# A change to a kernel

A Trainium2 kernel in raw Bass. Each change is traced through the code before it is run; then its result is given, and at the end why.

## The inputs

From the reference program:

~~~python
D_MODEL = 1024
BATCH = 1
SEQ = 256
DEPTH = 2
GRID_W = 64
CTX_LEN = 256
HEAD_DIM = 64
ATTN_WIDTH = D_MODEL // 2
N_Q_HEADS = ATTN_WIDTH // HEAD_DIM
N_KV_HEADS = 2
Q_GROUP = N_Q_HEADS // N_KV_HEADS
KV_WIDTH = N_KV_HEADS * HEAD_DIM
ATTN_SCALE = HEAD_DIM ** -0.5
Q_BLOCK = 128
ROPE_THETA = 10000.0
POOL_WINDOWS = (2, 4, 8, 16)
POOL_WIDTH = D_MODEL - ATTN_WIDTH
POOL_GROUP_DIM = POOL_WIDTH // len(POOL_WINDOWS)
IN_A_WIDTH = ATTN_WIDTH + 2 * KV_WIDTH + POOL_WIDTH
OUT_A_WIDTH = ATTN_WIDTH + POOL_WIDTH
CHUNK = 128
GMLP_WIDTH = D_MODEL
GMLP_GROUPS = 8
GMLP_GROUP_DIM = GMLP_WIDTH // GMLP_GROUPS
D_FF = 2816
N_MOD = 9
EPS = 1e-6
N_EVEN = (DEPTH + 1) // 2
N_ODD = DEPTH // 2
CHUNK_2 = 64
ROPE_BASE = 10000.0
RET_HEADS = 4
RET_DIM = 128
RET_VDIM = 128
ATT_HEADS = 8
ATT_DIM = 64
ATT_LEFT_CHUNKS = 8
REL_CLIP = 128
REL_SIZE = CHUNK_2 - 1 + REL_CLIP + 1
SB_HEADS = 16
SB_DIM = 64
SB_BLOCK = 128
N_EXPERTS = 16
N_GROUPS = 4
TOP_K = 2
D_EXPERT = 512
def setup_inputs(seed=0):
    out = dict(first_inputs(seed))
    for name, value in second_inputs(seed + 1).items():
        if name != "x":
            out[name + "_2"] = value
    return out
def setup_inputs(seed=0):
    import zlib
    import numpy as np
    out = dict(_drawn_inputs(seed))
    spreads = {}
    factors = {'qk_norm_g': 5.309,
     'norm1_g_2': 4.371,
     'att_q_norm_g_2': 5.34,
     'att_k_norm_g_2': 7.848,
     'att_rel_bias_2': 3.883}
    for name, (base, spread) in spreads.items():
        noise = np.random.default_rng([zlib.crc32(name.encode()), seed]).standard_normal(out[name].shape)
        drawn = base * np.exp(spread * noise) if base else spread * noise
        out[name] = __import__('jax').numpy.asarray(drawn.astype(out[name].dtype))
    for name, factor in factors.items():
        out[name] = (out[name] * factor).astype(out[name].dtype)
    return out
~~~

## The kernel

This version passes the check below. Parts that the changes do not touch are left out, as marked.

~~~python
from contextlib import ExitStack
import numpy as np
import concourse.bass as bass
from concourse import mybir
ALU = mybir.AluOpType
ACT = mybir.ActivationFunctionType
AX = mybir.AxisListType
F32 = mybir.dt.float32
F32R = mybir.dt.float32r
P = 128
D = 1024
KT = D // P
S = 256
TT = S // P
FF = 2816
FT = FF // P
GRID_W = 64
THETA = 10000.0
# ... lines 19 to 25 left out
UW = KT * 2 * P
CAP = 96
# ... lines 28 to 34 left out
SLOTS = 4
BANK = 512
SIGMOID, SQRT, EXP_LN, GELU, SILU = 2, 3, 6, 11, 18
# ... lines 38 to 48 left out
FFN_UNITS = [("up", i) for i in range(4)]
# ... lines 50 to 53 left out
Y_BANK = ((4, 0), (4, 1), (5, 0), (5, 1), (6, 0), (6, 1), (7, 0), (2, 0))
# ... lines 55 to 87 left out
)
UNIT0 = {}
_u = 0
# ... lines 91 to 96 stand in the diff
O_FIRST = {"q": 0, "k": 4, "v": 8}
O_SCORES = (4, 6, 8, 10, 14, 15, 18, 19)
O_SUMS = tuple(n + 3 for n in O_SCORES)
O_OUT = (10, 12, 20, 21, 22, 23, 24, 25)
O_STEPS = 27
LIN0 = {"a_in": 0, "a_out": 5, "c_in": 9, "c_out": 17, "e_in": 21, "e_out": 35, "o_in": 39, "o_out": 51}
HEAD0 = {"a": 0, "e": 3, "r": 7}
ROT0 = {"a": 0, "e": 3}
HEAD_NORMS = {"a": (3, 4), "e": (4, 4), "r": (2, 0)}
ROT_BANK_A = (2, 3, 0)
LIN_TILE0 = {"a_in": 0, "c_in": 6, "e_in": 14, "o_in": 28}
UPDATES = {"load": 0, "down0": 16, "a_out": 24, "down1": 32, "down2": 40, "c_out": 48, "down3": 56, "e_out": 64,
           "moe0": 72, "o_out": 80, "moe1": 88}
SPLIT0, _u = {}, 0
# ... lines 111 to 113 left out
    SPLIT0[_name] = _u
# ... lines 115 to 130 left out
TAB, _c = {}, 0
for _name, _n in _TABS:
    TAB[_name] = slice(_c, _c + _n)
    _c += _n
NTABS = _c
NORMS = ((2 * S, 0, 0, 1, 0, "load"), (2 * S, 0, 3, 4, 1, "down0"), (S, 0, 6, 7, 2, "a_out"),
# ... lines 137 to 173 left out
    inv = THETA ** (-np.arange(0, 32, 2) / 32.0)
# ... lines 175 to 177 left out
    inv = THETA ** (-np.arange(0, P, 2) / float(P))
# ... lines 179 to 189 left out
    decay = np.stack([np.where(seen, g ** d, 0.0) * P ** -0.5 for g in gamma])
# ... lines 191 to 194 left out
    before = np.concatenate([strict, np.ones((P, P)), strict], 1)
# ... lines 196 to 203 left out
    def wait(self):
        self.eng.wait_ge(self.sem, self.n)
# ... lines 206 to 219 left out
def wait(eng, sem, value):
    if not isinstance(value, int) or value > 0:
        eng.wait_ge(sem, value)
def row(ap, i):
    return ap[:, bass.ds(i, 1), :].rearrange("p a n -> p (a n)")
def program(nc, x_in, cols_in, tabs_in, pool_w_in, w_sp_in, b_sp_in, router_in, router_b_in, rel_in,
            mod_w, mod_dual, mod_rows, up_w, down_w, lin_w, moe_w, ext_dram, out):
    with ExitStack() as ctx:
# ... lines 228 to 231 left out
        def rounded(name, at, shape):
            return nc.alloc_sbuf_tensor_at(name, shape, F32R, offset=at)
        ring_at = -(-nc.sbuf_base // 32) * 32
        ring = sb("ring", [P, SLOTS, FT * P])
# ... lines 236 to 245 left out
        SG_at = -(-nc.sbuf_base // 32) * 32
        SG = sb("SG", [P, 4, BANK])
        CAT_at = -(-nc.sbuf_base // 32) * 32
        CAT = sb("CAT", [P, KT, S])
        CB_at = -(-nc.sbuf_base // 32) * 32
        CB = sb("CB", [P, NE, S])
        cols = sb("cols", [P, NCOLS])
        tabs_at = -(-nc.sbuf_base // 32) * 32
# ... lines 254 to 256 left out
        w_sp = sb("w_sp", [P, 8, P])
        b_sp_at = -(-nc.sbuf_base // 32) * 32
        b_sp = sb("b_sp", [P, 8, P])
# ... lines 260 to 267 left out
        roots = sb("roots", [P, 2, 2 * S])
# ... lines 269 to 271 left out
        small = sb("small", [P, 64])
        eps = sb("eps", [P, 1])
        work = sb("work", [P, 24, 32])
        combT = rs[0:NE, 0:S]
        PS = ctx.enter_context(nc.psum_tensor("PS", [P, 8, BANK], F32))
        full = [sem(f"weights_full{s}") for s in range(SLOTS)]
        moe_full = [sem(f"moe_full{s}") for s in range(MOE_SLOTS)]
        unit_done = sem("unit_done")
# ... lines 280 to 284 left out
        ld_first, ld_rest, ld_ext, bias_masked = sem("ld_first"), sem("ld_rest"), sem("ld_ext"), sem("bias_masked")
# ... lines 286 to 294 left out
        lin_ready = sem("lin_ready")
        hsq_ready, hms_psum, hn_ready = (
            sem(n) for n in ("hsq_ready", "hms_psum", "hn_ready"))
        rot_psum, rot_ready = sem("rot_psum"), sem("rot_ready")
        pool_psum, pool_ready, poolw_psum = sem("pool_psum"), sem("pool_ready"), sem("poolw_psum")
        at_biased = sem("at_biased")
        at_scores, at_max, at_exp, at_probs, at_tpsum, at_tready, at_out, at_kept = (
            sem(n) for n in ("at_scores", "at_max", "at_exp", "at_probs", "at_tpsum", "at_tready",
                             "at_out", "at_kept"))
        cat_ready = sem("cat_ready")
        v_sums, v_ready, sv_psum = sem("v_sums"), sem("v_ready"), sem("sv_psum")
        v_squared, v_summed = sem("v_squared"), sem("v_summed")
        re_scores, re_decayed, re_out, re_kept = (
            sem(n) for n in ("re_scores", "re_decayed", "re_out", "re_kept"))
# ... lines 309 to 313 left out
        w_high, w_low = sem("w_high"), sem("w_low")
# ... lines 315 to 323 left out
        hr_ready = sem("hr_ready")
# ... lines 325 to 327 left out
        def tab(name):
            return tabs[:, TAB[name]]
        def col(name):
            return cols[:, COL[name]]
# ... lines 332 to 334 left out
        def landed(u):
            return 16 * ((u - (6 * NE if u >= UNIT0["o_in"] else 0)) // SLOTS + 1)
# ... lines 337 to 352 left out
        IN_HIGH = [rounded(f"IN_HIGH{i}", G_at + (7168 + UW * i) * 4, [P, UW])[:, :] for i in range(2)]
        def by_tile(ap):
            return ap.rearrange("p (k c) -> p k c", k=KT)
# ... lines 356 to 361 stand in the diff
            v = g_flat[:, at:at + n]
            if len(shape) == 1:
                return v
            if len(shape) == 2:
                return v.rearrange("p (a b) -> p a b", a=shape[0])
            return v.rearrange("p (a b c) -> p a b c", a=shape[0], b=shape[1])
        A_QK, A_SQ, A_R = scratch(0, 1536), scratch(1536, 1536), scratch(3072, 1536)
        A_V, A_P, A_POOLED = scratch(4608, 4, P), scratch(5120, TT, 512), scratch(6144, 4, S)
        PROBS, PT = scratch(7168, 6, 512), scratch(10240, 2, 512)
        C_U, C_V, C_T = scratch(0, 8, S), scratch(2048, TT, D), scratch(4096, 8, S)
# ... lines 372 to 379 stand in the diff
        def at_width(which, t):
            return 4 * P if which == "a" else (t + 1) * P
        def at_col(what, s, n=1):
            first = {"top": 40, "neg": 46, "sum": 52, "inv": 58}[what] + s % 6
            return small[:, first:first + n]
# ... lines 385 to 419 left out
        at = 2 * KT * WIDE
# ... lines 421 to 432 left out
        PLACE_W = small[:, 26:28]
# ... lines 434 to 464 left out
        def _(sp):
            def load(u, g, turns, count, width, src):
                if isinstance(count, int) and UNIT0["o_in"] <= count - 1 < UNIT0["o_in"] + SLOTS:
                    count = UNIT0["moe0"] + SLOTS + 1 + O_IN_TAKES[u % SLOTS]
                wait(sp, unit_done, count - SLOTS)
                dst = ring[:, u % SLOTS, 0:width]
                if len(src.shape) == 3:
                    dst = dst.rearrange("p (d n) -> p d n", d=src.shape[1])
                sp.dma_start(dst, src).then_inc(full[u % SLOTS], 16)
            def source(w, i):
                return w[bass.ds(i, 1)].rearrange("a p n -> p (a n)")
            def stream(name, n, w, first, width=UW, peel=0):
                u0 = UNIT0[name]
                repeat(sp, n, SLOTS, lambda g, s, i: load(u0 + s, g, 1, i + (u0 + 1), width,
                                                          source(w, i + first)), peel)
# ... lines 480 to 493 left out
            def ffn(f):
                lead, first = 2, UNIT0["ffn%d" % f if f else "up0"]
                def unit(i):
# ... lines 497 to 503 left out
                    kind, at = FFN_UNITS[i]
# ... lines 505 to 515 left out
            def moe(l):
                u0 = UNIT0[f"moe{l}"]
                for p, (e, i) in enumerate(MOE_ORDER):
                    free = u0 + p - MOE_SLOTS + 1 if p >= MOE_SLOTS else u0 - SLOTS + MOE_TAKES[moe_slot(l, p)] + 1
                    sp.wait_ge(unit_done, free)
                    sp.dma_start(moe_ring[:, moe_slot(l, p), :], moe_w[6 * (NE * l + e) + i])\
                        .then_inc(moe_full[moe_slot(l, p)], 16)
            def rest_pass(l):
# ... lines 524 to 526 left out
                with sp.If(sp.value_load(over[0:1, 0:1], min_val=0, max_val=1) > 0):
                    sp.wait_ge(unit_done, u0 + NE * 6)
                    def body(g, s, i):
                        wait(sp, sems["unit"], i - 3)
                        sp.dma_start(ring[:, s, 0:UW], source(moe_w, i + NE * 6 * l)).then_inc(sems[f"full{s}"], 16)
                    repeat(sp, NE * 6, SLOTS, body, peel=1)
                    sp.wait_ge(sems["unit"], NE * 6)
# ... lines 534 to 536 left out
            stream("a_out", 4, lin_w, LIN0["a_out"])
            ffn(1)
            ffn(2)
# ... lines 540 to 546 stand in the diff
            for i, (kind, c) in enumerate(O_UNITS):
                load(UNIT0["o_in"] + i, 0, 0, UNIT0["o_in"] + i + 1, UW, source(lin_w, LIN0["o_in"] + O_FIRST[kind] + c))
            stream("o_out", 4, lin_w, LIN0["o_out"])
# ... lines 550 to 557 left out
        def _(pe):
            mm, tr = pe.matmul, pe.transpose
            def arrived(u, g=0, turns=0):
                pe.wait_ge(full[u % SLOTS], g * (16 * turns) + landed(u))
            def mod_unit(i):
# ... lines 563 to 566 left out
                last.then_inc(unit_done, 1)
# ... lines 568 to 612 left out
            def mean_square(n, d):
                pe.wait_ge(sq_ready, KT * n + d + 1)
                N = NORMS[n][0]
# ... lines 616 to 752 left out
            def lead_products(name, n, bank=0):
                pairs = in_pairs(name, 0, in_high(name, 0))
                for k in range(KT):
                    (h_split if name in SPLIT0 else h_arrived)(n, k)
                    for c in range(2):
                        for j, (w, h) in enumerate(pairs):
                            last = mm(PS[:, bank, c * S:(c + 1) * S], w[:, k, c * P:(c + 1) * P], h[:, k, :],
                                      start=(k + c + j == 0), stop=(k == KT - 1 and j == len(pairs) - 1),
                                      skip_group_check=True)
                return last
            def in_products(name, i, s, dst, weights_move, at):
                pairs = in_pairs(name, i, in_high(name, i))
                for k in range(KT):
                    for j, (w, h) in enumerate(pairs):
                        a, b = (h[:, k, at], w[:, k, :]) if weights_move else (w[:, k, at], h[:, k, :])
                        last = mm(dst, a, b, start=(k + j == 0), stop=(k + j == KT + len(pairs) - 2))
                return last
# ... lines 770 to 787 left out
            def by_tokens(name, n, unit, tile):
                t0 = LIN_TILE0[name] + tile
                def body(g, s, i):
                    in_arrived(name, unit, g, s, i)
                    wait(pe, lin_ready, i + (t0 - 3))
                    for t in range(TT):
                        last = in_products(name, unit + i, s, PS[:, (tile + s) % 4, t * S:(t + 1) * S], True,
                                           slice(t * P, (t + 1) * P))
                    last.then_inc(unit_done, 1)
                repeat(pe, n, SLOTS, body)
# ... lines 798 to 820 left out
            def head_norm(which, sq, mean, chunks=None):
                n, bank = HEAD_NORMS[which]
                for c in chunks or range(n):
                    pe.wait_ge(hsq_ready, HEAD0[which] + c + 1)
                    mm(PS[:, bank + c, :], tab(mean), sq[:, c * BANK:(c + 1) * BANK], start=True, stop=True)\
                        .then_inc(hms_psum, 1)
            def rotation(src, width, rot):
                for c in range(0, width, BANK):
                    n = min(BANK, width - c)
                    mm(PS[:, c // BANK, 0:n], tab(rot), src[:, c:c + n], start=True, stop=True)\
                        .then_inc(rot_psum, 1)
            def attention(which, behind_two=None):
                first = 0 if which == "a" else 16
                for r in range(11):
# ... lines 835 to 865 left out
                    if r >= 3:
# ... lines 867 to 872 left out
                        for k in range(keys):
                            for half in range(2):
# ... lines 875 to 878 left out
                                last = mm(PS[64 * half:64 * half + 64, 6 + i % 2, t * P:(t + 1) * P], v,
                                          PT[:, half, k * P:(k + 1) * P], start=(k == 0), stop=(k == keys - 1),
                                          skip_group_check=True)
                        last.then_inc(at_out, 2)
            def mixer_a():
# ... lines 884 to 894 left out
                def turn_pairs(c):
                    at = slice(c * BANK, min((c + 1) * BANK, 5 * S))
                    pe.wait_ge(hn_ready, c + 1)
                    mm(PS[:, ROT_BANK_A[c], 0:at.stop - at.start], tab("rot_axial"), A_QK[:, at], start=True, stop=True)\
                        .then_inc(rot_psum, 1)
# ... lines 900 to 912 left out
                pe.wait_ge(lin_ready, 6)
# ... lines 914 to 921 left out
                pe.wait_ge(rot_ready, 3)
# ... lines 923 to 929 left out
                pe.wait_ge(at_kept, 4)
                out_proj("a_out", 2)
            def mixer_c():
                by_features("c_in", 4, 0, 0, 4)
                by_tokens("c_in", 4, 4, 4)
                for g in range(8):
                    if g % 4 == 0:
                        pe.wait_ge(v_ready, g // 2 + 2)
                    for t in range(TT):
                        last = mm(PS[:, 4 + g // 2, (g % 2) * S + t * P:(g % 2) * S + (t + 1) * P],
                                  C_V[:, t, g * P:(g + 1) * P], w_sp[:, g, :], start=True, stop=True)
                    if g % 2:
# ... lines 942 to 985 stand in the diff
                        pe.wait_ge(sb_z, p)
                    for cut, keys, queries in ((slice(0, S), slice(0, P), slice(0, S)), (slice(S, S + P), slice(P, S), slice(P, S))):
                        for half in range(2):
# ... lines 989 to 1001 left out
                def pair_out(p):
                    pe.wait_ge(lin_ready, t0 + O_AT["v", p // 2] + 1)
# ... lines 1004 to 1007 left out
                    for t, cut, keys in ((0, slice(0, S), slice(0, S)), (1, slice(P, S), slice(S, S + P))):
                        for half in range(2):
                            at = 128 * p + 64 * half
                            last = mm(PS[64 * half:64 * half + 64, 4 + p % 2, cut], O_V[:, t, at:at + 64], a[:, half, keys],
                                      start=(t == 0), stop=(t == 1), skip_group_check=True)
# ... lines 1013 to 1019 stand in the diff
                        pair_sums(O_SUMS.index(n))
                    if n in O_SCORES:
# ... lines 1022 to 1216 left out
                            last.then_inc(sems["unit"], 1)
# ... lines 1218 to 1227 left out
                            last.then_inc(sems["unit"], 1)
# ... lines 1229 to 1246 left out
        def _(act):
            line = Line(act, act_line)
            af = act.activation
            def load_table(number):
                act.add_instruction(mybir.InstLoadActFuncSet(name=nc.get_next_instruction_name(), ins=[], outs=[],
                                                             act_func_set_id=number))
# ... lines 1253 to 1316 left out
            def split_in(name, i):
                u = UNIT0[name] + i
                act.wait_ge(full[u % SLOTS], landed(u))
                early = i < 2 and name != "o_in"
                act.wait_ge(unit_done, u - 3 if early else max(UNIT0[name], u - 1))
                af(in_high(name, i), by_tile(ring[:, u % SLOTS, 0:UW]), ACT.Copy).then_inc(w_high, 1)
# ... lines 1323 to 1408 left out
            def attention(which):
                first = 0 if which == "a" else 16
                cat0 = 0 if which == "a" else 4
                for r in range(11):
                    if r < 8:
                        W = at_width(which, r % 2)
                        for s in (2 * r, 2 * r + 1):
# ... lines 1416 to 1419 left out
                            af(PROBS[:, s % 6, 0:W], src, ACT.Exp, scale=(0.125 if which == "a" else 1.0),
                               bias=at_col("neg", s), accum_out=at_col("sum", s)).then_inc(at_exp, 1)
                    if 2 <= r <= 9:
                        q = r - 2
                        W = at_width(which, q % 2)
# ... lines 1425 to 1433 left out
            def mixer_a():
                def square(c):
                    w = slice(c * BANK, (c + 1) * BANK)
                    act.wait_ge(lin_ready, c + 1)
                    af(A_SQ[:, w], A_QK[:, w], ACT.Square).then_inc(hsq_ready, 1)
# ... lines 1439 to 1449 left out
                for c in range(2):
                    af(A_POOLED[:, 2 * c:2 * c + 2, :], PS[:, 4 + c, :].rearrange("p (g n) -> p g n", g=2),
                       ACT.Copy).then_inc(pool_ready, 1)
                attention("a")
                out_parts(2, at_kept, 4, cat_ready, 1)
            def mixer_c():
                for t in range(4):
                    evacuate("c_in", t, t, C_U[:, 2 * t:2 * t + 2, :], func=ACT.Gelu_apprx_tanh)
                for t in range(4):
                    cut = slice(t * S, (t + 1) * S)
                    evacuate("c_in", 4 + t, 4 + t, C_V[:, :, cut], func=ACT.Gelu_apprx_tanh)
                    act.wait_ge(lin_ready, LIN_TILE0["c_in"] + 5 + t)
                    for i in range(TT):
                        last = af(C_SQ[:, i, cut], C_V[:, i, cut], ACT.Square, accum_out=small[:, 4 * i + t:4 * i + t + 1])
                    last.then_inc(v_squared, 1)
                act.wait_ge(v_summed, 1)
# ... lines 1466 to 1488 stand in the diff
                    kind, c = O_UNITS[i]
                    act.wait_ge(unit_done, UNIT0["o_in"] + i + 1)
                    src = PS[:, 6 + i % 2, :].rearrange("p (t n) -> p t n", t=2)
# ... lines 1492 to 1496 left out
                    last.then_inc(lin_ready, 1)
                def split_o(i):
                    u = UNIT0["o_in"] + i
                    act.wait_ge(full[u % SLOTS], landed(u))
                    act.wait_ge(unit_done, max(UNIT0["o_in"], u - 2))
                    af(in_high("o_in", i), by_tile(ring[:, u % SLOTS, 0:UW]), ACT.Copy).then_inc(w_high, 1)
                def softplus(p):
# ... lines 1504 to 1508 left out
                    line.wait()
                    line(af(e, e, ACT.Exp, scale=-1.0))
                    line.wait()
                    af(e, e, ACT.Ln, bias=1.0).then_inc(sb_log, 1)
                def weights(p):
                    a = o_work("z", p)
                    act.wait_ge(sb_w, p + 1)
                    af(a, a, ACT.Exp).then_inc(sb_a, 1)
                def kept(p):
                    act.wait_ge(sb_out, p + 1)
                    af(CAT[:, p, :], PS[:, 4 + p % 2, 0:S], ACT.Copy).then_inc(sb_kept, 1)
# ... lines 1520 to 1559 left out
                def outputs(e):
                    act.wait_ge(mo_tready, e0 + e + 1)
                    for n in range(2):
                        if e == NE - 1 and n == 0:
                            act.wait_ge(y_half, l + 1)
                        else:
                            act.wait_ge(unit_done, u0 + MOE_AT[e, 5] + 1)
                        af(YGH[0:CAP, n * BANK:(n + 1) * BANK], PS[0:CAP, n, :], ACT.Copy,
                           scale=PLACE_W[0:CAP, e % 2:e % 2 + 1]).then_inc(mo_yhigh, 1)
# ... lines 1569 to 1574 left out
                def turned(e):
                    act.wait_ge(mo_gtpsum, e0 + e + 1)
                    af(GXH[:, :], PS[:, 0, 0:ET * CAP], ACT.Copy).then_inc(mo_gthigh, 1)
# ... lines 1578 to 1624 left out
                            act.wait_ge(sems["unit"], e * 6 + (f + 1))
# ... lines 1626 to 1681 left out
        def _(dve):
# ... lines 1683 to 1759 left out
            def split_in(name, units):
                for i in units:
                    u = UNIT0[name] + i
                    dve.wait_ge(w_high, SPLIT0[name] + i + 1)
                    tt(by_tile(ring_low[:, u % SLOTS, 0:UW]), by_tile(ring[:, u % SLOTS, 0:UW]), in_high(name, i),
                       ALU.subtract).then_inc(w_low, 1)
# ... lines 1766 to 1852 left out
            def gate_columns(f):
                N = NORMS[FFNS[f][0]][0]
# ... lines 1855 to 1934 left out
            def attention(which, behind_two=None):
# ... lines 1936 to 1938 left out
                for r in range(9):
                    if which == "a" and r == 2:
                        behind_two()
                    if r < 8:
                        W = at_width(which, r % 2)
                        for s in (2 * r, 2 * r + 1):
                            dve.wait_ge(at_scores, first + s + 1)
                            if which == "e":
                                if s >= 6:
                                    dve.wait_ge(at_tpsum, first + s - 5)
                                c0 = P if r % 2 == 0 else 0
# ... lines 1950 to 1953 left out
                                line(dve.tensor_reduce(at_col("top", s), PS[:, s % 4, 0:W], AX.X, ALU.max))
# ... lines 1955 to 1959 left out
                    if r >= 1:
                        q = r - 1
                        W = at_width(which, q % 2)
# ... lines 1963 to 1968 left out
            def mixer_a():
# ... lines 1970 to 1973 left out
                def pooled():
# ... lines 1975 to 1978 left out
                    last.then_inc(cat_ready, 1)
                attention("a", pooled)
                add_out("a_out", 0, 5, 2)
            def mixer_c():
# ... lines 1983 to 1988 left out
                line.wait()
                for half in range(2):
                    for t in range(TT):
                        v = C_V[:, t, half * BANK:(half + 1) * BANK]
                        ts(v, v, small[:, 20 + t:21 + t], None, ALU.mult).then_inc(v_ready, 1)
                def gated(g):
                    dve.wait_ge(dve_line, line.n - (1 if g < 7 else 0))
                    last = dve.tensor_tensor(CAT[:, g, :], C_T[:, g, :], C_U[:, g, :], ALU.mult)
                    if g == 7:
                        last.then_inc(cat_ready, 1)
                for g in range(8):
# ... lines 2000 to 2004 left out
                             in1=b_sp[:, g, :].unsqueeze(1).to_broadcast([P, TT, P]), op0=ALU.mult, op1=ALU.add))
                    if g:
                        gated(g - 1)
# ... lines 2008 to 2030 stand in the diff
                    dve.wait_ge(sb_scores, p + 1)
                    if p >= 6:
# ... lines 2033 to 2035 left out
                def logs(p):
                    z, l = o_work("z", p), o_work("l", p)
                    dve.wait_ge(sb_log, p + 1)
                    stt(out=l, in0=z, scalar=0.0, in1=l, op0=ALU.max, op1=ALU.add).then_inc(sb_l, 1)
# ... lines 2040 to 2141 left out
                def outputs(e):
                    for n in range(2):
                        dve.wait_ge(mo_yhigh, 2 * (e0 + e) + n + 1)
                        w = slice(n * BANK, (n + 1) * BANK)
                        stt(out=YGL[0:CAP, w], in0=PS[0:CAP, n, :], scalar=PLACE_W[0:CAP, e % 2:e % 2 + 1],
                            in1=YGH[0:CAP, w], op0=ALU.mult, op1=ALU.subtract).then_inc(mo_y, 1)
                def gated(e, f):
                    dve.wait_ge(mo_silu, 4 * (e0 + e) + f + 1)
                    w = slice(f * P, (f + 1) * P)
                    if f == 0 and e0 + e:
                        dve.wait_ge(mo_gtpsum, e0 + e)
                    tt(GT[0:CAP, w], GATE[0:CAP, w], PS[0:CAP, 2 + f % 2, P:2 * P], ALU.mult)\
                        .then_inc(mo_g, 1)
                def turned(e):
                    dve.wait_ge(mo_gthigh, e0 + e + 1)
                    tt(GXL[:, :], PS[:, 0, 0:ET * CAP], GXH[:, :], ALU.subtract).then_inc(mo_gtready, 1)
# ... lines 2158 to 2208 left out
                            wait(dve, sems["unit"], e * 6 - 6)
# ... lines 2210 to 2240 left out
    both = np.stack([gate, up], 1).reshape(KT, P, 2, m // P, P)
# ... lines 2242 to 2297 left out
~~~

## The check

Each version is built for the chip and then run in the instruction-level simulator with its race detector on. The run must end, and the outputs must be finite and agree with the reference within bounds. A version can fail by a data race, a semaphore race, a deadlock, NaN or inf, wrong values, a read of memory that it has not written, or a refusal by the build. The simulator fills memory that was never written with NaN and refuses most reads of bytes that still belong to an earlier tile. The race detector takes semaphore waits and drains, with what follows from them, as order. Queue order serves between TensorE's matmuls and transposes, except in the row-tile case below; on another engine it does not order a compute instruction's write after an earlier compute instruction's read, whatever the distance. It also counts as data races, when nothing orders them, two engines on one PSUM bank and 32-partition quadrant, reads included; two matmuls from different row tiles of one tiling mode into one bank and quadrant; and two Pool instructions in which different Q7 cores both read or both write the same 16 partitions, the cores being counted from each operand's start partition. A wait on an engine's compute instruction covers its earlier compute instructions. Most reads of SBUF or PSUM bytes last written under another tensor's name are refused, padding included.

## Change 1, to the kernel above

~~~diff
--- before.py
+++ after.py
@@ -91,6 +91,21 @@
 for _name, _n in UNITS:
     UNIT0[_name] = _u
     _u += _n
+E_UNITS = (("aq", 0), ("ak", 0), ("aq", 1), ("ak", 1), ("av", 0), ("av", 1), ("rq", 0), ("rk", 0), ("rq", 1), ("rk", 1),
+           ("rv", 0), ("rv", 1), ("rg", 0), ("rg", 1))
+E_AT = {unit: i for i, unit in enumerate(E_UNITS)}
+E_FIRST = {"rq": 0, "rk": 2, "aq": 4, "ak": 6, "rg": 8, "rv": 10, "av": 12}
+E_COLS = {"rq": 0, "rk": 1024, "aq": 2048, "ak": 3072}
+E_BUFFER = {2: 0, 3: 1, 4: 2, 5: 0, 6: 1, 7: 2, 8: 0, 9: 1, 10: 0, 11: 1, 12: 0, 13: 1}
+E_BEFORE = {5: 2, 6: 3, 7: 4, 8: 5, 9: 6, 10: 8, 11: 9, 12: 10, 13: 11}
+E_SPLIT_AT = {2 * (i - 2) if i < 10 else 2 * (i - 1): i for i in E_BUFFER}
+E_SCORES = (7, 9, 10, 12, 13, 15, 16, 18)
+E_TURNS = tuple(n + 2 for n in E_SCORES)
+E_OUT = tuple(n + 4 for n in E_SCORES)
+E_MEANS, E_ROTATIONS = (2, 4, 6, 8), (14, 16, 18, 20)
+E_RET_SCORES, E_RET_OUT, E_RET_MEANS = (18, 20, 22, 22), (22, 24), (23, 25)
+E_RET_BANK, E_RET_OUT_BANK = (5, 5, 0, 1), (5, 2)
+E_STEPS = 28
 O_UNITS = (("q", 0), ("k", 0), ("q", 1), ("k", 1), ("v", 0), ("q", 2), ("k", 2), ("q", 3), ("k", 3), ("v", 1),
            ("v", 2), ("v", 3))
 O_AT = {unit: i for i, unit in enumerate(O_UNITS)}
@@ -356,6 +371,8 @@
         def in_high(name, i):
             if name == "o_in":
                 return by_tile(O_HIGH[i % 3])
+            if name == "e_in" and i >= 2:
+                return by_tile(E_HIGH[E_BUFFER[i]])
             return by_tile(FFN_HIGH[2 + i] if i < 2 else IN_HIGH[(i + 1) % 2])
         def scratch(at, *shape):
             n = int(np.prod(shape))
@@ -372,8 +389,16 @@
         C_SQ = CAT[:, :, :].rearrange("p a b -> p (a b)").rearrange("p (t n) -> p t n", t=TT)
         E_QK, E_G = scratch(0, 4096), scratch(4096, 1024)
         E_V = scratch(5120, TT, 1024)
-        E_T, E_R = scratch(7168, 2048), scratch(9216, 2048)
+        E_T = scratch(9728, 1024)
+        E_PROBS, E_PT = scratch(7168, 6, S), scratch(8704, 4, S)
+        w_sp_flat, b_sp_flat = (ap[:, :, :].rearrange("p a b -> p (a b)") for ap in (w_sp, b_sp))
+        E_SQ = [roots[:, i, :] for i in range(2)]
+        E_WIDE = (b_sp_flat[:, BANK:2 * BANK], w_sp_flat[:, BANK:2 * BANK])
+        E_ROT_T, E_ROT_R = w_sp_flat[:, 0:BANK], b_sp_flat[:, 0:BANK]
         BIAS = CB[:, 0:8, :]
+        E_HIGH = (rounded("E_HIGH0", CB_at + 8 * S * 4, [P, UW])[:, :],
+                  rounded("E_HIGH1", tabs_at + TAB["pool"].start * 4, [P, UW])[:, :],
+                  rounded("E_HIGH2", SG_at, [P, UW])[:, :])
         CAT_LOW = by_tile(FFN_HIGH[3])
         OUT_HIGH = [h_parts[:, 4 * i:4 * i + 4, :].rearrange("p a b -> p (a b)").rearrange("p (k c) -> p k c", k=KT)
                     for i in range(2)]
@@ -540,7 +565,8 @@
             stream("c_in", 8, lin_w, LIN0["c_in"])
             stream("c_out", 4, lin_w, LIN0["c_out"])
             ffn(3)
-            stream("e_in", 14, lin_w, LIN0["e_in"])
+            for i, (kind, c) in enumerate(E_UNITS):
+                load(UNIT0["e_in"] + i, 0, 0, UNIT0["e_in"] + i + 1, UW, source(lin_w, LIN0["e_in"] + E_FIRST[kind] + c))
             stream("e_out", 4, lin_w, LIN0["e_out"])
             moe(0)
             rest_pass(0)
@@ -942,44 +968,120 @@
                         last.then_inc(sv_psum, 1)
                 pe.wait_ge(cat_ready, 2)
                 out_proj("c_out", 5)
+            def half_unit(name, units, after, i, c):
+                bank = 6 + i % 2
+                if c == 0:
+                    pe.wait_ge(w_low, SPLIT0[name] + i + 1)
+                    if i >= 2:
+                        pe.wait_ge(lin_ready, LIN_TILE0[name] + i - 1)
+                if i == 0:
+                    last = lead_products(name, after, bank) if c == 0 else None
+                else:
+                    last = in_products(name, i, 0, PS[:, bank, c * S:(c + 1) * S], units[i][0].endswith("v"),
+                                       slice(c * P, (c + 1) * P))
+                if last is not None and (c or i == 0):
+                    last.then_inc(unit_done, 1)
             def mixer_e():
-                by_features("e_in", 10, 0, 0, 6)
-                by_tokens("e_in", 4, 10, 10)
-                pe.wait_ge(lin_ready, LIN_TILE0["e_in"] + 14)
-                rotation(E_QK, 2048, "rot_half")
-                pe.wait_ge(rot_ready, 7)
-                head_norm("e", E_T, "mean64")
-                for h in range(4):
+                t0 = LIN_TILE0["e_in"]
+                halves = (slice(0, 64), slice(64, 128))
+                def scores(r):
+                    i, t = r // 2, r % 2
+                    W, q0, k0 = at_width("e", t), 2048 + i * S + t * P, 3072 + i * S
+                    pe.wait_ge(hn_ready, HEAD0["e"] + 2 * (i // 2) + 2)
+                    for half in range(2):
+                        if r:
+                            pe.wait_ge(at_biased, 2 * r - 1 + half)
+                        mm(PS[:, half, 0:W], E_QK[halves[half], q0:q0 + P], E_QK[halves[half], k0:k0 + W], start=True,
+                           stop=True).then_inc(at_scores, 1)
+                def turns(r):
+                    for half in range(2):
+                        s = 2 * r + half
+                        pe.wait_ge(at_probs, 16 + s + 1)
+                        if r and half == 0:
+                            pe.wait_ge(at_tready, 16 + 2 * r)
+                        for k in range(r % 2 + 1):
+                            last = mm(PS[:, 2, half * S + k * P:half * S + (k + 1) * P], E_PROBS[:, s % 6, k * P:(k + 1) * P],
+                                      tab("flip"), start=True, stop=True)
+                        last.then_inc(at_tpsum, 1)
+                def outputs(r):
+                    i, t = r // 2, r % 2
+                    pe.wait_ge(lin_ready, t0 + E_AT["av", i // 2] + 1)
+                    pe.wait_ge(at_tready, 16 + 2 * r + 2)
+                    if t == 0 and i:
+                        pe.wait_ge(at_kept, 4 + i)
+                    for k in range(t + 1):
+                        for half in range(2):
+                            at = 512 + (2 * i + half) * 64
+                            last = mm(PS[halves[half], 3, t * P:(t + 1) * P], E_V[:, k, at:at + 64],
+                                      E_PT[:, 2 * (r % 2) + half, k * P:(k + 1) * P], start=(k == 0), stop=(k == t),
+                                      skip_group_check=True)
+                    last.then_inc(at_out, 2)
+                def mean_squares(c):
+                    pe.wait_ge(hsq_ready, HEAD0["e"] + c + 1)
+                    if c:
+                        pe.wait_ge(hr_ready, HEAD0["e"] + c)
+                    mm(PS[:, 4, :], tab("mean64"), E_SQ[c % 2], start=True, stop=True).then_inc(hms_psum, 1)
+                def turn_pairs(c):
+                    kind, h = E_UNITS[6 + c]
+                    at = E_COLS[kind] + h * BANK
+                    pe.wait_ge(lin_ready, t0 + 6 + c + 1)
+                    if c == 0:
+                        pe.wait_ge(hr_ready, HEAD0["e"] + 4)
+                    else:
+                        pe.wait_ge(rot_ready, ROT0["e"] + c)
+                    mm(PS[:, 4, :], tab("rot_half"), E_QK[:, at:at + BANK], start=True, stop=True).then_inc(rot_psum, 1)
+                def retention_scores(h):
+                    pe.wait_ge(rot_ready, ROT0["e"] + 2 * (h // 2) + 2)
+                    if h == 1:
+                        pe.wait_ge(re_decayed, 1)
+                    if h == 2:
+                        pe.wait_ge(at_biased, 16)
                     for t in range(TT):
-                        last = mm(PS[:, h, t * S:(t + 1) * S], E_QK[:, 1024 + h * S + t * P:1024 + h * S + (t + 1) * P],
-                                  E_QK[:, h * S:(h + 1) * S], start=True, stop=True)
+                        last = mm(PS[:, E_RET_BANK[h], t * S:(t + 1) * S],
+                                  E_QK[:, 1024 + h * S + t * P:1024 + h * S + (t + 1) * P], E_QK[:, h * S:(h + 1) * S],
+                                  start=True, stop=True)
                     last.then_inc(re_scores, 1)
-                for h in range(4):
-                    pe.wait_ge(re_decayed, h + 1)
-                    for t in range(TT):
-                        last = mm(PS[:, 4 + h // 2, (h % 2) * S:(h % 2 + 1) * S], E_V[:, t, h * P:(h + 1) * P],
-                                  SG[:, h, t * S:(t + 1) * S], start=(t == 0), stop=(t == TT - 1))
-                    last.then_inc(re_out, 1)
-                head_norm("r", E_T[:, 1024:2048], "mean128")
+                def retention_out(c):
+                    pe.wait_ge(lin_ready, t0 + E_AT["rv", c] + 1)
+                    if c:
+                        pe.wait_ge(at_tready, 32)
+                    pe.wait_ge(re_decayed, 2 * c + 2)
+                    for h in (2 * c, 2 * c + 1):
+                        for t in range(TT):
+                            last = mm(PS[:, E_RET_OUT_BANK[c], (h % 2) * S:(h % 2 + 1) * S], E_V[:, t, h * P:(h + 1) * P],
+                                      SG[:, h, t * S:(t + 1) * S], start=(t == 0), stop=(t == TT - 1))
+                        last.then_inc(re_out, 1)
+                def retention_means(c):
+                    pe.wait_ge(hsq_ready, HEAD0["r"] + c + 1)
+                    if c:
+                        pe.wait_ge(hr_ready, HEAD0["r"] + 1)
+                    else:
+                        pe.wait_ge(rot_ready, ROT0["e"] + 4)
+                    mm(PS[:, 4, :], tab("mean128"), E_SQ[c], start=True, stop=True).then_inc(hms_psum, 1)
+                for n in range(E_STEPS):
+                    half_unit("e_in", E_UNITS, 6, n // 2, n % 2)
+                    if n in E_OUT:
+                        outputs(E_OUT.index(n))
+                    if n in E_TURNS:
+                        turns(E_TURNS.index(n))
+                    if n in E_MEANS:
+                        mean_squares(E_MEANS.index(n))
+                    if n in E_ROTATIONS:
+                        turn_pairs(E_ROTATIONS.index(n))
+                    if n in E_RET_OUT:
+                        retention_out(E_RET_OUT.index(n))
+                    if n in E_RET_MEANS:
+                        retention_means(E_RET_MEANS.index(n))
+                    for h in range(4):
+                        if n == E_RET_SCORES[h]:
+                            retention_scores(h)
+                    if n in E_SCORES:
+                        scores(E_SCORES.index(n))
                 pe.wait_ge(cat_ready, 4)
-                attention("e")
                 pe.wait_ge(at_kept, 8)
                 out_proj("e_out", 7)
             def mixer_o():
                 t0 = LIN_TILE0["o_in"]
-                def half_unit(i, c):
-                    bank = 6 + i % 2
-                    if c == 0:
-                        pe.wait_ge(w_low, SPLIT0["o_in"] + i + 1)
-                        if i >= 2:
-                            pe.wait_ge(lin_ready, t0 + i - 1)
-                    if i == 0:
-                        last = lead_products("o_in", 8, bank) if c == 0 else None
-                    else:
-                        moves = O_UNITS[i][0] == "v"
-                        last = in_products("o_in", i, 0, PS[:, bank, c * S:(c + 1) * S], moves, slice(c * P, (c + 1) * P))
-                    if last is not None and (c or i == 0):
-                        last.then_inc(unit_done, 1)
                 def pair_scores(p):
                     pe.wait_ge(lin_ready, t0 + O_AT["k", p // 2] + 1)
                     if p:
@@ -1013,7 +1115,7 @@
                     last.then_inc(sb_out, 1)
                 for n in range(O_STEPS):
                     if n < 24:
-                        half_unit(n // 2, n % 2)
+                        half_unit("o_in", O_UNITS, 8, n // 2, n % 2)
                     if n in O_OUT:
                         pair_out(O_OUT.index(n))
                     if n in O_SUMS:
@@ -1466,23 +1568,91 @@
                 af(small[:, 18:20], small[:, 16:18], ACT.Sqrt, scale=1.0 / D, bias=eps[:, 0:1]).then_inc(v_sums, 1)
                 out_parts(5, cat_ready, 2)
             def mixer_e():
-                for t in range(8):
-                    evacuate("e_in", t, t, E_QK[:, t * BANK:(t + 1) * BANK], reverse=t in (4, 5))
-                for t in (8, 9):
-                    evacuate("e_in", t, t, E_G[:, (t - 8) * BANK:(t - 7) * BANK], func=ACT.Silu)
-                for t in range(10, 14):
-                    evacuate("e_in", t, t, E_V[:, :, (t - 10) * S:(t - 9) * S])
-                act.wait_ge(lin_ready, LIN_TILE0["e_in"] + 14)
-                act.wait_ge(rot_ready, 7)
-                head_norm("e", E_QK[:, 2048:4096], E_T, E_R)
-                act.wait_ge(hn_ready, HEAD0["e"] + 4)
-                for c in range(2):
+                def evacuate_e(i):
+                    kind, c = E_UNITS[i]
+                    act.wait_ge(unit_done, UNIT0["e_in"] + i + 1)
+                    src = PS[:, 6 + i % 2, :]
+                    if kind == "rg":
+                        last = af(E_G[:, c * BANK:(c + 1) * BANK], src, ACT.Silu)
+                    elif kind in E_COLS:
+                        dst = E_QK[:, E_COLS[kind] + c * BANK:E_COLS[kind] + (c + 1) * BANK]
+                        if kind == "aq":
+                            dst, src = (ap.rearrange("p (b n) -> p b n", n=P) for ap in (dst, src))
+                            src = src[:, :, ::-1]
+                        last = af(dst, src, ACT.Copy)
+                    else:
+                        at = (512 if kind == "av" else 0) + c * S
+                        last = af(E_V[:, :, at:at + S], src.rearrange("p (t n) -> p t n", t=TT), ACT.Copy)
+                    last.then_inc(lin_ready, 1)
+                def split_e(i):
+                    u = UNIT0["e_in"] + i
+                    act.wait_ge(full[u % SLOTS], landed(u))
+                    act.wait_ge(unit_done, UNIT0["e_in"] + (E_BEFORE[i] + 1 if i in E_BEFORE else 0))
+                    af(in_high("e_in", i), by_tile(ring[:, u % SLOTS, 0:UW]), ACT.Copy).then_inc(w_high, 1)
+                def squares_of(c):
+                    kind, h = E_UNITS[c]
+                    at = E_COLS[kind] + h * BANK
+                    act.wait_ge(lin_ready, LIN_TILE0["e_in"] + c + 1)
+                    if c >= 2:
+                        act.wait_ge(hms_psum, HEAD0["e"] + c - 1)
+                    af(E_SQ[c % 2], E_QK[:, at:at + BANK], ACT.Square).then_inc(hsq_ready, 1)
+                def roots_of(which, c):
+                    act.wait_ge(hms_psum, HEAD0[which] + c + 1)
+                    if which == "r":
+                        act.wait_ge(hn_ready, HEAD0["e"] + 4)
+                    elif c >= 2:
+                        act.wait_ge(hn_ready, HEAD0["e"] + c - 1)
+                    w = E_WIDE[c % 2]
+                    line(af(w, PS[:, 4, :], ACT.Ln, bias=eps[:, 0:1]))
+                    line.wait()
+                    af(w, w, ACT.Exp, scale=-0.5).then_inc(hr_ready, 1)
+                def probabilities(r):
+                    W = at_width("e", r % 2)
+                    for s in (2 * r, 2 * r + 1):
+                        act.wait_ge(at_max, 8 + r + 1)
+                        p = E_PROBS[:, s % 6, 0:W]
+                        af(p, p, ACT.Exp, bias=at_col("neg", s), accum_out=at_col("sum", s)).then_inc(at_exp, 1)
+                def turned(r):
+                    W = at_width("e", r % 2)
+                    act.wait_ge(at_tpsum, 16 + 2 * r + 2)
+                    for half in range(2):
+                        if r >= 2:
+                            act.wait_ge(at_out, 16 + 2 * r - 2)
+                        af(E_PT[:, 2 * (r % 2) + half, 0:W], PS[:, 2, half * S:half * S + W], ACT.Copy).then_inc(at_tready, 1)
+                def kept(i):
+                    act.wait_ge(at_out, 16 + 4 * i + 4)
+                    af(CAT[:, 4 + i, :], PS[:, 3, 0:S], ACT.Copy).then_inc(at_kept, 1)
+                def retained(c):
                     act.wait_ge(re_out, 2 * c + 2)
-                    af(E_T[:, c * BANK:(c + 1) * BANK], PS[:, 4 + c, :], ACT.Copy).then_inc(re_kept, 1)
-                act.wait_ge(re_kept, 2)
-                head_norm("r", E_T[:, 0:1024], E_T[:, 1024:2048], E_R)
-                act.wait_ge(cat_ready, 4)
-                attention("e")
+                    t = E_T[:, c * BANK:(c + 1) * BANK]
+                    af(t, PS[:, E_RET_OUT_BANK[c], :], ACT.Copy).then_inc(re_kept, 1)
+                    act.wait_ge(re_kept, c + 1)
+                    act.wait_ge(hms_psum, HEAD0["e"] + 4)
+                    af(E_SQ[c], t, ACT.Square).then_inc(hsq_ready, 1)
+                load_table(EXP_LN)
+                for n in range(E_STEPS):
+                    if n % 2 == 0 and 2 <= n <= 24:
+                        evacuate_e(n // 2 - 1)
+                    if n in E_MEANS:
+                        squares_of(E_MEANS.index(n))
+                    for i in range(4):
+                        if n == E_OUT[2 * i + 1] + 1:
+                            kept(i)
+                    if n - 1 in E_TURNS:
+                        turned(E_TURNS.index(n - 1))
+                    if n - 1 in E_SCORES:
+                        probabilities(E_SCORES.index(n - 1))
+                    if n - 1 in E_MEANS:
+                        roots_of("e", E_MEANS.index(n - 1))
+                    if n - 1 in E_RET_OUT:
+                        retained(E_RET_OUT.index(n - 1))
+                    if n - 1 in E_RET_MEANS:
+                        roots_of("r", E_RET_MEANS.index(n - 1))
+                    if n in E_SPLIT_AT:
+                        split_e(E_SPLIT_AT[n])
+                load_table(SILU)
+                evacuate_e(12)
+                evacuate_e(13)
                 out_parts(7, at_kept, 8, cat_ready, 4)
             def mixer_o():
                 def evacuate_o(i):
@@ -2008,23 +2178,80 @@
                 gated(7)
                 add_out("c_out", 72, 5, 5)
             def mixer_e():
-                line(ts(small[:, 24:25], col("aq_gain"), 0.125, None, ALU.mult))
-                split_in("e_in", range(2, 14))
-                dve.wait_ge(lin_ready, LIN_TILE0["e_in"] + 14)
-                rotation("e", E_QK, 2048, E_T, E_R, "cos_half", "sin_half")
-                head_norm("e", E_QK[:, 2048:4096], E_R, (small[:, 24:25],) * 2 + (col("ak_gain"),) * 2)
-                for h in range(4):
+                def biased(r):
+                    i, t = r // 2, r % 2
+                    W, c0 = at_width("e", t), P if t == 0 else 0
+                    for s in (2 * r, 2 * r + 1):
+                        dve.wait_ge(at_scores, 16 + s + 1)
+                        if s >= 6:
+                            dve.wait_ge(at_tpsum, 16 + s - 5)
+                        dve.tensor_tensor_reduce(
+                            E_PROBS[:, s % 6, 0:W], PS[:, s % 2, 0:W], BIAS[:, 2 * i + s % 2, c0:c0 + W], 1.0, -3.0e38, ALU.add,
+                            ALU.max, at_col("top", s)).then_inc(at_biased, 1)
+                    dve.wait_ge(at_biased, 2 * r + 2)
+                    ts(at_col("neg", 2 * r, 2), at_col("top", 2 * r, 2), -1.0, None, ALU.mult).then_inc(at_max, 1)
+                def scaled(r):
+                    W = at_width("e", r % 2)
+                    dve.wait_ge(at_exp, 16 + 2 * r + 2)
+                    line(dve.reciprocal(at_col("inv", 2 * r, 2), at_col("sum", 2 * r, 2)))
+                    line.wait()
+                    for s in (2 * r, 2 * r + 1):
+                        p = E_PROBS[:, s % 6, 0:W]
+                        ts(p, p, at_col("inv", s), None, ALU.mult).then_inc(at_probs, 1)
+                def normed(c):
+                    kind, h = E_UNITS[c]
+                    at = E_COLS[kind] + h * BANK
+                    t = E_QK[:, at:at + BANK]
+                    dve.wait_ge(hr_ready, HEAD0["e"] + c + 1)
+                    stt(out=t, in0=t, scalar=small[:, 24:25] if kind == "aq" else col("ak_gain"), in1=E_WIDE[c % 2],
+                        op0=ALU.mult, op1=ALU.mult).then_inc(hn_ready, 1)
+                def rotated(c):
+                    kind, h = E_UNITS[6 + c]
+                    at = E_COLS[kind] + h * BANK
+                    src = E_QK[:, at:at + BANK]
+                    tiles = lambda ap: ap.rearrange("p (a n) -> p a n", n=S)
+                    wide = lambda name: tab(name).unsqueeze(1).to_broadcast([P, TT, S])
+                    dve.wait_ge(lin_ready, LIN_TILE0["e_in"] + 6 + c + 1)
+                    line(tt(tiles(E_ROT_T), tiles(src), wide("cos_half"), ALU.mult))
+                    dve.wait_ge(rot_psum, ROT0["e"] + c + 1)
+                    line(tt(tiles(E_ROT_R), tiles(PS[:, 4, :]), wide("sin_half"), ALU.mult))
+                    line.wait()
+                    tt(src, E_ROT_T, E_ROT_R, ALU.add).then_inc(rot_ready, 1)
+                def decayed(h):
                     dve.wait_ge(re_scores, h + 1)
-                    tt(SG[:, h, :], PS[:, h, :], tab("decay")[:, h * BANK:(h + 1) * BANK], ALU.mult)\
+                    tt(SG[:, h, :], PS[:, E_RET_BANK[h], :], tab("decay")[:, h * BANK:(h + 1) * BANK], ALU.mult)\
                         .then_inc(re_decayed, 1)
-                head_norm("r", E_T[:, 0:1024], E_R, (None, None))
-                dve.wait_ge(hn_ready, HEAD0["r"] + 2)
-                for c in range(2):
+                def retained(c):
+                    t = E_T[:, c * BANK:(c + 1) * BANK]
+                    dve.wait_ge(hr_ready, HEAD0["r"] + c + 1)
+                    tt(t, t, E_WIDE[c], ALU.mult).then_inc(hn_ready, 1)
+                def gated(c):
                     w = slice(c * BANK, (c + 1) * BANK)
+                    dve.wait_ge(hn_ready, HEAD0["r"] + c + 1)
+                    dve.wait_ge(lin_ready, LIN_TILE0["e_in"] + E_AT["rg", c] + 1)
                     tt(CAT[:, 2 * c:2 * c + 2, :].rearrange("p a n -> p (a n)"), E_T[:, w], E_G[:, w], ALU.mult)\
                         .then_inc(cat_ready, 1)
-                dve.wait_ge(cat_ready, 4)
-                attention("e")
+                line(ts(small[:, 24:25], col("aq_gain"), 0.125, None, ALU.mult))
+                line.wait()
+                dve.wait_ge(bias_masked, 1)
+                for n in range(E_STEPS + 1):
+                    if n - 2 in E_SCORES:
+                        scaled(E_SCORES.index(n - 2))
+                    if n - 2 in E_MEANS:
+                        normed(E_MEANS.index(n - 2))
+                    if n - 1 in E_SCORES:
+                        biased(E_SCORES.index(n - 1))
+                    if n - 1 in E_ROTATIONS:
+                        rotated(E_ROTATIONS.index(n - 1))
+                    for h in range(4):
+                        if n - 1 == E_RET_SCORES[h]:
+                            decayed(h)
+                    if n - 2 in E_RET_MEANS:
+                        retained(E_RET_MEANS.index(n - 2))
+                    if n in E_SPLIT_AT:
+                        split_in("e_in", (E_SPLIT_AT[n],))
+                gated(0)
+                gated(1)
                 add_out("e_out", 144, 2, 7)
             def mixer_o():
                 def masked(p):
~~~

### Trace

1. The hunks in order.
- Unit tables: `E_UNITS`, the split buffers and places, and the step numbers of a 28-step pipeline.
- `in_high`: e_in units from 2 on use `E_HIGH`, three buffers over CB's upper half, tabs from "pool", and SG.
- Scratch: `E_T` moves to 9728; `E_PROBS` and `E_PT` are new; `E_SQ` lies in roots; `E_WIDE`, `E_ROT_T` and `E_ROT_R` lie in w_sp and b_sp.
- SP: e_in loads are unrolled in the new order.
- PE: `half_unit` becomes shared. mixer_e is interleaved: units in banks 6/7, scores 0/1, turns 2, outputs 3, means and rotations 4, retention 5, 5, 0, 1, then 5 and 2.
- ACT and DVE: mixer_e is rewritten to the same steps.

2. Space and layout. Scratch: E_QK 0–4096, E_G to 5120, E_V to 7168, E_PROBS 6·256 to 8704, E_PT 4·256 to 9728, E_T 1024 to 10752. Nothing overlaps, and the region ends below A's printed end of 11264. CB is 16·256 columns. BIAS takes 2048 of them, and E_HIGH0 takes exactly the other 2048. SG is 4·512 = 2048, exactly E_HIGH2. E_HIGH1 covers 2048 columns of tabs from "pool" on; the list `_TABS` is left out, as is the place of FFN_HIGH, so neither is judged.

3. Tile mapping. aq0 loads weights 4, aq1 5, ak 6/7, rq 0/1, rk 2/3, rg 8/9, rv 10/11, av 12/13. Destinations are E_QK 2048, 3072, 0 and 1024, E_G, and E_V at 0 and 512. The removed code had tiles 0–7 in order through E_QK, tiles 4 and 5 reversed, then G, then V. The two agree. `src[:, :, ::-1]` reverses each 128 queries, and the "flip" matmul restores them.

4. Split buffers. Steps: unit 2→0, 3→2, 4→4, 5→6, 6→8, 7→10, 8→12, 9→14, 10→18, 11→20, 12→22, 13→24. Reuse: unit 5 waits for unit 2 done, 7 for 4, 10 for 8, 13 for 11. Each matches the last holder in `E_BUFFER`. Unit 10 at ACT step 18 waits for PE step 17 and is needed at PE 20. Unit 13 at ACT 24 waits for PE 23 and is needed at PE 26. The ring slot of unit i is loaded only after unit i-4, so ring_low is free as well. w_high increments stay in unit order, as `SPLIT0[name] + i + 1` requires.

5. Does decay overwrite E_HIGH2 while it is in use? Its last holder is unit 7, read at PE 14/15. `decayed(0)` waits re_scores 1, issued at PE 18. MATMULs complete in program order per the Trainium skill's TensorE page, so those reads are over. DVE's own read in `split_in` at step 10 is behind many waits on later DVE instructions. This closes.

6. Start. PE 0 puts unit 0 in bank 6 through `lead_products`, which needs h of norm 6. That norm needs the ffn3 updates, which empty banks 4–7 and 2. Unit 1 takes bank 7. Unit 2 waits lin_ready 14+1 = 15, the evacuation of unit 0. ACT 2 evacuates unit 0, squares it (hsq 4), and PE 2 then makes hms 4. ACT 3 makes hr_ready 4; PE 4 waits `HEAD0["e"] + c` = 4. Roots for c=2 (ACT 7) wait hn_ready 4, given by DVE 4. E_WIDE and E_SQ are guarded by hn_ready and hms_psum two chunks back.

7. First score, r=0, PE 7: hn_ready 5 comes from normed(1) at DVE 6. DVE 8 biases it after at_scores 18 and gives at_max 9. ACT 8 exponentiates, then splits unit 6, and DVE 8 finishes that split. DVE 9 scales it, and PE 9's `turns(0)` waits at_probs 17, 18. ACT 10 copies (at_tready 18), and PE 11 runs `outputs(0)`. No cycle appears. The at_max count relies on eight from attention "a", whose increment line is left out; one per r, like the new code, would fit.

8. Middle, the tightest place. PE 12 runs turns(2), which needs scaled(2) at DVE 12 and at_tready 20 from turned(1) at ACT 12. That needs only PE 11, since unit 5's evacuation in front of it also needs PE 11. DVE 12's scale needs ACT 11, which needs DVE 11, which needs PE 10. PE 14 runs outputs(2), which waits at_kept 5 from ACT 14. In front of kept(0), ACT 14 evacuates unit 6 (PE 13); kept itself waits at_out 20, from outputs(1) at PE 13. The pairs PE 17/ACT 17 and PE 20/ACT 20 work alike.

9. Ring slots of six. Biased(3) writes E_PROBS slots 0 and 1 and the small columns of s=6, 7. It waits at_tpsum 17, 18, so turns(0) is over. That in turn followed at_probs of scaled(0), after DVE's own reads of top and sum. ACT's write of sum for s=6 follows at_max 12, a later DVE instruction than the reciprocal. E_PT: turned(2) waits at_out 18, which is outputs(0). All are ordered.

10. Same-engine reuse of E_ROT_T on DVE. Is the add in rotated(0) (DVE 15) ordered before the write in rotated(1) (DVE 17)? The lin_ready 22 wait does not supply it, because unit 7 ends before DVE 15 matters. But DVE 16 runs biased(5) with `dve.wait_ge(at_biased, 2 * r + 2)` on its own later instruction, and scaled(5) in DVE 17 has `line.wait()`. Later pairs are separated by scaled(6) at DVE 18 and scaled(7) at DVE 20. E_ROT_R has the same cover.

11. Bank 4: turn_pairs(0) waits hr_ready 7, so ACT has read the last mean. Each later rotation waits rot_ready of the one before. retention_means(0) waits rot_ready 7 and means(1) waits hr_ready 8. There is no conflict.

12. Banks 0, 1, 2, 3, 5. Scores r half 0 wait at_biased 2r-1, half 1 wait 2r, so each bank's reader is over. Row tile 0 always uses bank 0 and row tile 64 always bank 1. Output halves lie in different quadrants of bank 3; `start` of t=1 clears only bits, and t=0's data is complete. Retention scores 1 into bank 5 wait re_decayed 1; scores 2 and 3 into banks 0 and 1 come after at_biased 16. retention_out(0) in bank 5 waits re_decayed 2, and out(1) in bank 2 waits at_tready 32. Bank sharing closes.

13. Last trips. PE 22: rv0 is unit 10, evacuated at ACT 22. ACT 23 does kept(3) and retained(0); PE 23 waits hsq_ready 8 from that. PE 24 waits re_decayed 4 (DVE 23) and unit 11 (ACT 24). PE 25 waits hsq 9 (ACT 25) and hr 8 (ACT 24). ACT 26 makes the last roots, and DVE 27 the last norm. PE 26 waits lin_ready 26, unit 11. ACT then evacuates 12 and 13, giving lin_ready 28, equal to `LIN_TILE0["o_in"]`. gated gives cat_ready 4, and at_kept ends at 8. The DVE loop reaches 28, enough for every `n - 2`.

14. Tables. Exp and Ln run under `load_table(EXP_LN)`, Silu after `load_table(SILU)`; Copy and Square run under both. The loads of the code that follows are left out. Gain column 24 is written and waited for, and BIAS waits bias_masked. w_sp and b_sp are not read after mixer_c in the printed lines, and their new readers follow new writes under the same tensor.

15. No fault was found. The riskiest new access is the reuse of E_ROT_T and E_PROBS on DVE, closed by `dve.wait_ge(at_biased, 2 * r + 2)`, `line.wait()` and the at_tpsum wait. What remains open is the overlay on tabs and CB, whose neighbours are left out. The forecast is that the version passes.

Verdict before the run: it passes the check (chance of passing: 77 in 100).

### Result

The version passed the check.

## Why change 1 passed

A near version failed with a data race:

~~~text
PsumBankConflict: PSUM bank conflict (core 0): PE WRITE(PS) and the earlier DVE READ(PS) both use PSUM bank 5, partitions 0-31, and nothing orders them: the earlier instruction is DVE instruction #1001 and engine PE is only synchronized with DVE instructions through #997.
Prior Instruction I-24485 : DVE TensorTensor wait:S[re_scores]>=2 out=[dt.float32@SG_set+512:[[2048, 128], [1, 512]]] in=[dt.float32@PS_set+2560:[[4096, 128], [1, 512]], dt.float32@tabs_set+5008:[[7824, 128], [1, 512]]] op=AluOpType.mult  update:S[re_decayed]++1
[cut]
~~~

From that version to this one:

~~~diff
--- before.py
+++ after.py
@@ -1046,6 +1046,6 @@
                     if c:
                         pe.wait_ge(at_tready, 32)
+                    pe.wait_ge(re_decayed, 2 * c + 2)
                     for h in (2 * c, 2 * c + 1):
-                        pe.wait_ge(re_decayed, h + 1)
                         for t in range(TT):
                             last = mm(PS[:, E_RET_OUT_BANK[c], (h % 2) * S:(h % 2 + 1) * S], E_V[:, t, h * P:(h + 1) * P],
~~~

The place most easily broken is bank 5. `E_RET_BANK, E_RET_OUT_BANK = (5, 5, 0, 1), (5, 2)` gives it the scores of heads 0 and 1 and then the output of both. `retention_out(0)` is held by `pe.wait_ge(re_decayed, 2 * c + 2)`, which is 2. So `decayed(0)` and `decayed(1)` have both read the bank before the first output matmul writes it.

The near version waited inside the loop with `pe.wait_ge(re_decayed, h + 1)`. Head 0's matmuls then needed only 1, while `decayed(1)` could still be reading bank 5. The message names that read: `wait:S[re_scores]>=2`, output at `SG_set+512` (head 1), input at `PS_set+2560` (5 × 512, bank 5), DVE #1001 with PE synchronized only through #997. The PE write is not printed in full; it is likely head 0's first output matmul. Head 0's columns are the first half of the bank, but other columns would not help: the task's race rule and the Trainium skill's PSUM page both go by bank and quadrant.

For c=1 the output is in bank 2 and the scores in banks 0 and 1, so the old waits would likely have been enough there (not run alone). The bank's earlier reuse, head 1's scores over head 0's, is held by `pe.wait_ge(re_decayed, 1)`.

On a chip. No chip run of this version is shown, and a pass in the simulator leaves that open.

The trace in hindsight. The forecast was right. Step 12 decided the real risk: it gives "retention_out(0) in bank 5 waits re_decayed 2", the very order the near version lacked, though it does not say that a wait for 1 would let head 0 write under head 1's read. Step 15 ranks the DVE reuse of E_ROT_T and E_PROBS as riskiest and leaves bank 5 out. Recounts agree: at_kept 5 from ACT 14, hr_ready 7 and 8, rot_ready 7, and re_decayed 2 from DVE 21 before PE 22. The pass settles for the checker the doubts of steps 2 and 15 on the tabs and CB overlays, and of step 7 on the at_max count, all of which rested on left-out lines.

To carry over. When a pipeline puts a result into a PSUM bank that held several earlier tiles, check that the first write waits for the last reader of every one of them, not only for the input it consumes.
